# A change to a kernel

A Trainium2 kernel in Tile. Each change is traced through the code before it is run; then its result is given, and at the end why.

## The inputs

From the reference program:

~~~python
D_MODEL = 1024
BATCH = 1
SEQ = 512
DEPTH = 1
ATTN_GROUPS = ((128, 1), (512, 4), (2048, 16))
N_ATTN_GROUPS = len(ATTN_GROUPS)
HEADS_PER_GROUP = 6
ATTN_HEADS = N_ATTN_GROUPS * HEADS_PER_GROUP
HEAD_DIM = 64
ATTN_WIDTH = ATTN_HEADS * HEAD_DIM
ATTN_OUT_WIDTH = HEADS_PER_GROUP * HEAD_DIM
REL_BUCKETS = 32
REL_MAX_DISTANCE = 2048
POOL_WINDOWS = (2, 4, 8, 16)
POOL_WIDTH = D_MODEL
POOL_GROUP = POOL_WIDTH // len(POOL_WINDOWS)
SSD_INNER = D_MODEL
SSD_HEAD_DIM = 64
SSD_HEADS = SSD_INNER // SSD_HEAD_DIM
SSD_GROUPS = 2
SSD_STATE = 128
SSD_CONV = 4
SSD_CHUNK = 128
SSD_XBC = SSD_INNER + 2 * SSD_GROUPS * SSD_STATE
D_FF = 2816
FFN_CONV = 3
N_BRANCH = 3
NORM_EPS = 1e-6
IN_SPLIT_SIZES = (ATTN_WIDTH, ATTN_WIDTH, ATTN_WIDTH, POOL_WIDTH, SSD_INNER, SSD_XBC, SSD_HEADS, N_BRANCH * D_MODEL)
IN_WIDTH = sum(IN_SPLIT_SIZES)
kernel_name = "hybrid_gated_dilattn_pool_ssd_trunk"
~~~

The reference program's inputs, by name, type and shape:

~~~text
x: float32 [1, 512, 1024]
rel_bias: float32 [32, 18]
ln1_g: float32 [1, 1024]
w_in: float32 [1, 1024, 10128]
b_gate: float32 [1, 3072]
w_a: float32 [1, 384, 1024]
pool_w: float32 [1, 4, 256, 256]
pool_scale: float32 [1, 1024]
w_b: float32 [1, 1024, 1024]
ssd_conv_w: float32 [1, 4, 1536]
ssd_conv_b: float32 [1, 1536]
ssd_dt_bias: float32 [1, 16]
ssd_a_log: float32 [1, 16]
ssd_d: float32 [1, 16]
ssd_norm_w: float32 [1, 1024]
w_c: float32 [1, 1024, 1024]
w_o: float32 [1, 1024, 1024]
ln2_g: float32 [1, 1024]
ffn_w_up: float32 [1, 1024, 5632]
ffn_conv_w: float32 [1, 3, 5632]
ffn_conv_b: float32 [1, 5632]
ffn_w_down: float32 [1, 2816, 1024]
final_g: float32 [1024]
~~~

## The kernel

This version passes the check below. Parts that the changes do not touch are left out, as marked.

~~~python
import math
from contextlib import ExitStack
import numpy as np
import concourse.bass as bass
import concourse.tile as tile
from concourse import mybir
from concourse._compat import with_exitstack
F32 = mybir.dt.float32
F32R = mybir.dt.float32r
AF = mybir.ActivationFunctionType
OP = mybir.AluOpType
AX = mybir.AxisListType
P = 128
S = 512
D = 1024
KD = D // P
EPS = 1e-6
HEADS = 6
DH = 64
AW = 1152
GROUPS = ((128, 1), (512, 4), (2048, 16))
BUCKETS = 32
MAXDIST = 2048
NEG = -1e30
SH = 16
DFF = 2816
KF = DFF // P
C_Q, C_K, C_V = 0, AW, 2 * AW
C_POOL = 3 * AW
C_Z = C_POOL + D
C_XBC = C_Z + D
C_DT = C_XBC + 1536
C_GATE = C_DT + SH
R_OFF = (0, 384, 640)
R_LEN = (384, 256, 256)
R_ALL = 896
STEPS = (1, 1, 4)
def _bucket(dist):
    half = BUCKETS // 2
    if dist < half:
        return dist
    large = half + int(math.log(dist / half) / math.log(MAXDIST / half) * (BUCKETS - half))
    return min(large, BUCKETS - 1)
def _constants():
    eye = np.eye(P, dtype=np.float32)
    tri = np.triu(np.ones((P, P), np.float32))
    hot = np.zeros((BUCKETS + 1, R_ALL), np.float32)
    for (window, dil), off, n, zero, step in zip(GROUPS, R_OFF, R_LEN, (255, 127, 127), STEPS):
        for j in range(n):
            rel = (zero - j) // step
            if (zero - j) % step == 0 and 0 <= rel <= window // dil:
                hot[_bucket(rel * dil), off + j] = 1.0
            else:
                hot[BUCKETS, off + j] = NEG
    ramp = np.ones((4, 16), np.float32)
    for g in range(4):
        w = 2 << g
        for t in range(w):
            ramp[g, t] = w / (t + 1.0)
    return {"c_eye": eye, "c_tri": tri, "c_hot": hot, "c_ramp": ramp}
class Job:
    def __init__(self, parts, k, c, body):
        self.parts, self.k, self.c, self.body = parts, k, c, body
        self.raw = self.split = None
        self.late = self.short = False
@with_exitstack
def trunk(ctx: ExitStack, tc, out, x, rel_bias, ln1_g, w_in, b_gate, w_a, pool_w, pool_scale, w_b,
          ssd_conv_w, ssd_conv_b, ssd_dt_bias, ssd_a_log, ssd_d, ssd_norm_w, w_c, w_o, ln2_g,
          ffn_w_up, ffn_conv_w, ffn_conv_b, ffn_w_down, final_g, c_eye, c_tri, c_hot, c_ramp):
    nc = tc.nc
    act, dve, pool, pe, sp = nc.scalar, nc.vector, nc.gpsimd, nc.tensor, nc.sync
    x, w_in, w_a, w_b, w_c, w_o = x[0], w_in[0], w_a[0], w_b[0], w_c[0], w_o[0]
    w_up, w_down = ffn_w_up[0], ffn_w_down[0]
    out = out[0]
    cpool = ctx.enter_context(tc.tile_pool(name="const", bufs=1))
    rows = ctx.enter_context(tc.tile_pool(name="rows", bufs=1))
    wraw = ctx.enter_context(tc.tile_pool(name="wraw", bufs=2))
    wspl = ctx.enter_context(tc.tile_pool(name="wspl", bufs=2))
    upool = ctx.enter_context(tc.tile_pool(name="upool", bufs=1))
    big = ctx.enter_context(tc.tile_pool(name="big", bufs=NBIG))
    alp = ctx.enter_context(tc.tile_pool(name="alp", bufs=6))
    tiny = ctx.enter_context(tc.tile_pool(name="tiny", bufs=8))
    psum = ctx.enter_context(tc.tile_pool(name="psum", bufs=4, space=bass.MemoryType.PSUM))
    dram = ctx.enter_context(tc.tile_pool(name="dram", bufs=1, space=bass.MemoryType.DRAM))
    if ORDERED:
        ctx.enter_context(tc.manual_schedule(engines=ORDERED))
    def T(name, dt=F32, shape=(P, S)):
        return big.tile(list(shape), dt, name=name, tag="t")
    def A(name):
        return alp.tile([P, S], F32, name=name, tag="al")
    def MM(name):
        return psum.tile([P, S], F32, name=name, tag="mm")
    def SM(name):
        return psum.tile([P, S], F32, name=name, tag="sm")
    def small(name, shape, dt=F32):
        return tiny.tile(list(shape), dt, name=name, tag="tiny")
    eye = cpool.tile([P, P], F32, name="eye")
    tri = cpool.tile([P, P], F32, name="tri")
    ones = cpool.tile([P, P], F32, name="ones")
    waiting, running = [], []
    second = []
    def flush():
        while second:
            second.pop(0)()
    def step():
        flush()
        for it in list(running):
            try:
                next(it)
            except StopIteration:
                running.remove(it)
        if waiting:
            it = waiting.pop(0)
            running.append(it)
            try:
                next(it)
            except StopIteration:
                running.remove(it)
    def after(n, it):
        for _ in range(n):
            yield
        yield from it
    def finish():
        while waiting or running:
            step()
    def fetch(job, cuts=1):
        raw = job.raw = wraw.tile([P, job.k, job.c], F32, name="raw", tag="raw")
        at = 0
        for src in job.parts:
            n = src.shape[-1] // cuts
            for i in range(cuts):
                sp.dma_start(raw[:, :, at:at + n], src[:, :, i * n:(i + 1) * n])
                at += n
    def split(job, cuts=1, later=False, eng=None, halves=False):
        k, c = job.k, job.c
        h = wspl.tile([P, k, c], F32R, name="wh", tag="wh")
        l = wspl.tile([P, k, c], F32R, name="wl", tag="wl")
        w = c // cuts
        job.split = h, l
        def high(i):
            o = slice(i * w, (i + 1) * w)
            act.copy(h[:, :, o], job.raw[:, :, o])
        def low(i):
            o = slice(i * w, (i + 1) * w)
            (eng or dve).tensor_tensor(l[:, :, o], job.raw[:, :, o], h[:, :, o].bitcast(F32),
                                       OP.subtract)
        def lows():
            for i in range(cuts):
                low(i)
                yield
# ... lines 151 to 159 left out
        for _ in lows():
            pass
    def wsrc(w, k0, k1, c0, c1):
        return w[k0 * P:k1 * P, c0:c1].rearrange("(k p) c -> p k c", p=P)
    def mm3(ps, wh, wl, xh, xl, ks, first=True, last=True, flip=False):
        n, total = 0, 3 * len(ks)
        for a, b in ((wh, xh), (wh, xl), (wl, xh)):
            for k in ks:
                l, r = (b(k), a(k)) if flip else (a(k), b(k))
                pe.matmul(ps, l, r, start=first and n == 0, stop=last and n == total - 1)
                n += 1
    def chunk_a(ps, ws, j, xh, xl, ks, lo=0, hi=S, k0=0):
        wh, wl = ws
        mm3(ps[:, lo:hi], lambda k: wh[:, k0 + k, j * P:(j + 1) * P],
            lambda k: wl[:, k0 + k, j * P:(j + 1) * P],
            lambda k: xh(k)[:, lo:hi], lambda k: xl(k)[:, lo:hi], ks)
    def jobs_a(w, c0, count, xh, xl, nk, evac, width=256):
        per = width // P
        for i in range(0, count, per):
            def body(ws, i=i):
                for j in range(per):
                    ps = MM("pa")
                    chunk_a(ps, ws, j, xh, xl, range(nk))
                    evac(i + j, ps)
                    if nk > 4 or j % 2:
                        step()
            yield Job([wsrc(w, 0, nk, c0 + i * P, c0 + i * P + width)], nk, width, body)
    def jobs_b(parts_of, c, xh, xl, nk, evac, kstep=4, mk=None, blocks=range(4), tail=0,
               turn_over=False):
        acc = {}
        starts = list(range(0, nk, kstep))
        held = []
        def use(k0, k1, ws, tb):
            wh, wl = ws
            mm3(acc[tb][:, :c], lambda k: wh[:, k - k0, :], lambda k: wl[:, k - k0, :],
                lambda k: xh(k, tb), lambda k: xl(k, tb), range(k0, k1),
                k0 == 0, k1 == nk, flip=True)
        for n, k0 in enumerate(starts):
            k1 = min(nk, k0 + kstep)
            def body(ws, n=n, k0=k0, k1=k1):
                if n == 0:
                    for tb in blocks:
                        acc[tb] = (mk or MM)("pb")
                late = n >= len(starts) - tail
                if late:
                    held.append((k0, k1, ws))
                if late and n < len(starts) - 1:
                    return
                for tb in blocks:
                    for a in (held if late else [(k0, k1, ws)]):
                        use(*a, tb)
                    if k1 == nk:
                        evac(tb, acc[tb])
                    if tb % 2:
                        step()
            job = Job(parts_of(k0, k1), k1 - k0, c, body)
            job.short = len(blocks) < 4
            if turn_over and n == len(starts) - 1:
                job.late = True
                def body(ws, job=job, inner=body):
                    late_split.append(job.prepare(later=True))
                    inner(ws)
                job.body = body
            yield job
    def rstd_of(ss, cols, n):
        sq, v, r, t, r2 = (small(nme, [P, cols]) for nme in ("sq", "v", "r", "rt", "r2"))
        dve.tensor_scalar(v, ss, 1.0 / n, EPS, OP.mult, OP.add)
        act.activation(sq, v, AF.Sqrt)
        dve.reciprocal(r, sq)
        if cols == 1:
            dve.scalar_tensor_tensor(t, r, v, r, OP.mult, OP.mult)
        else:
            dve.tensor_mul(t, r, r)
            dve.tensor_mul(t, t, v)
        dve.tensor_scalar(t, t, -0.5, 1.5, OP.mult, OP.add)
        dve.tensor_mul(r2, t, r)
        return r2
    def squares(eng, src, ss):
        junk = T("junk")
        if eng is act:
            act.activation(junk, src, AF.Square, accum_out=ss)
        else:
            dve.scalar_tensor_tensor(junk, src, 1.0, src, OP.mult, OP.mult, accum_out=ss)
    def grow(src):
        g = rows.tile([P, D], F32, name="grow", tag="grow")
        sp.dma_start(g, src.partition_broadcast(P))
        return g
    def norm_turn(us, uh, ul, tb):
        for h in range(2):
            ps = SM("uT")
            for j in range(4):
                pe.transpose(ps[:, j * P:(j + 1) * P], us[h][:, j * P:(j + 1) * P], eye)
            pv = ps.rearrange("p (j t) -> p j t", j=4)
            hh = uh[:, 4 * h:4 * h + 4, tb * P:(tb + 1) * P]
            act.copy(hh, pv)
            dve.tensor_sub(ul[:, 4 * h:4 * h + 4, tb * P:(tb + 1) * P], pv, hh.bitcast(F32))
    def norm_early(t, g):
        ss, v0, xg = small("ss", [P, 1]), cpool.tile([P, 1], F32, name=f"v0_{len(V0)}"), T("xg")
        squares(act, t, ss)
        dve.tensor_scalar(v0, ss, 1.0 / D, EPS, OP.mult, OP.add)
        pool.tensor_tensor(xg, t, g[:, :S], OP.mult)
        V0.append(v0)
        return v0, xg
    def norm_late(t, g, v0, outs):
        ss, v, sq, r, rt = (small(n, [P, 1]) for n in ("ss", "v", "sq", "r", "rt"))
# ... lines 265 to 273 left out
        for o, src in outs(xg):
            dve.tensor_scalar(o, src, r, rt, OP.mult, OP.mult)
    V0 = []
    uh = upool.tile([P, KD, S], F32R, name="uh", tag="uh")
    ul = upool.tile([P, KD, S], F32R, name="ul", tag="ul")
    def uhk(k):
        return uh[:, k, :]
    def ulk(k):
        return ul[:, k, :]
    def columns(specs, name):
        total = sum(n for _, n in specs)
        r = T(name + "r")
        c = cpool.tile([P, total], F32, name=name)
        at, offs = 0, []
        for src, n in specs:
            sp.dma_start(r[at:at + n, :P], src)
            offs.append(at)
            at += n
        def turn():
            ps = SM(name + "p")
            pe.transpose(ps[:, :total], r[:total, :P], eye[:total, :total])
            dve.tensor_copy(c, ps[:, :total])
        return c, offs, turn
    bias = []
    def bias_rows():
# ... lines 299 to 302 left out
        sp.dma_start(hot[1][:BUCKETS + 1, :R_ALL - S], c_hot[:, S:])
        def part(tiles, lo, n):
            i = lo // S
            return tiles[i][:, lo - i * S:lo - i * S + n]
        def rows():
            rv = [T(f"rv{i}") for i in range(2)]
            rd = dram.tile([HEADS, R_ALL], F32, name="rdram")
# ... lines 310 to 332 left out
    def bias_of(g, h):
        if g == 0:
            return bias[h // 2][:, (h % 2) * 256:(h % 2) * 256 + 256]
        o = 256 * (g - 1) + (h % 2) * P
        return bias[3 + h // 2][:, o:o + P]
    def perm(ap, g):
        return ap if g == 0 else ap.rearrange("p (j r) -> p r j", r=4)
    def grouped(ap, g):
        return ap.rearrange("p (r j) -> p r j", r=4)[:, :, ::-1]
    def blocked(ap, g):
        return ap.rearrange("p (r j) -> p r j", r=4) if g == 0 else perm(ap, g)
    def plain(ap, g):
        return ap if g == 0 else ap.rearrange("p (r j) -> p r j", r=4)
    dtr = cpool.tile([P, 4, SH], F32, name="dtr")
    V, QK, OT, NM, LS = {}, {}, {}, {}, {}
    def v_jobs(g):
        extra = SH if g == 0 else 0
        def parts(k0, k1):
            c = C_V + 384 * g
            r = [wsrc(w_in, k0, k1, c, c + 384)]
            if extra:
                r.append(wsrc(w_in, k0, k1, C_DT, C_DT + SH))
            return r
        def evac(tb, ps):
            t = T(f"v{g}")
            (act.copy if tb % 2 else dve.tensor_copy)(t[:, :384], ps[:, :384])
            if extra:
                dve.tensor_copy(dtr[:, tb, :], ps[:, 384:400])
            if g == 0:
                V[g, tb] = t
                return
            if tb == 0:
                for n in range(4):
                    V[g, n] = T(f"vr{g}")
            for n in range(4):
                sp.dma_start(V[g, n][32 * tb:32 * tb + 32, :384], t[n:P:4, :384])
# ... lines 369 to 372 left out
            def body(ws, i=i):
                for j, which in enumerate("qk"):
                    ps = MM("pqk")
                    chunk_a(ps, ws, j, uhk, ulk, range(KD))
                    t = T(f"{which}{g}")
                    if which == "q":
                        act.mul(grouped(t, g), blocked(ps, g), 0.125)
                    else:
                        dve.tensor_copy(plain(t, g), perm(ps, g))
                    QK[which, g, i] = t
                    step()
            cq, ck = C_Q + 384 * g + i * P, C_K + 384 * g + i * P
            yield Job([wsrc(w_in, 0, KD, cq, cq + P), wsrc(w_in, 0, KD, ck, ck + P)], KD, 256, body)
    def attend(g):
        nm = cpool.tile([P, 4, HEADS], F32, name=f"nm{g}")
        ls = cpool.tile([P, 4, HEADS], F32, name=f"ls{g}")
# ... lines 389 to 453 left out
        def stats():
            for src, store, nme in ((nm, NM, "nmT"), (ls, LS, "lsT")):
                ps = SM("pst")
                for n in range(4):
                    pe.transpose(ps[:HEADS, n * P:(n + 1) * P], src[:, n, :], eye)
                t = T(nme)
                dve.tensor_copy(blocked(t[:HEADS], g), grouped(ps[:HEADS], g))
                store[g] = t
            return
            yield
        for c in range(3):
            for nb, bank in enumerate(banks):
                for hh in range(2):
                    waiting.append(item(2 * c + hh, nb, bank))
        waiting.append(after(2, stats()))
    AO = []
    def combine():
# ... lines 471 to 486 left out
        wd = dram.tile([3, HEADS, S], F32, name="wd")
# ... lines 488 to 501 left out
    def split_o(c):
        for g in (1, 2):
            dve.tensor_tensor(OT[0, c], OT[0, c], OT[g, c], OP.add)
        ah, al = T("ah", F32R), T("al", F32R)
        act.copy(ah, OT[0, c])
        AO.append((ah, al))
        yield
        dve.tensor_sub(al, OT[0, c], ah.bitcast(F32))
    ramp = cpool.tile([P, 4, 16], F32, name="ramp")
    DP, YB = {}, {}
    def pool_evac(m, ps):
        g = m // 2
        w = 2 << g
        u = T("pu")
        act.copy(u, ps)
        cur, sh = u, 1
        while sh < w:
            nxt = T("psw")
            pool.tensor_tensor(nxt[:, sh:], cur[:, sh:], cur[:, :S - sh], OP.add)
            pool.tensor_copy(nxt[:, :sh], cur[:, :sh])
            cur, sh = nxt, sh * 2
        pool.tensor_tensor(cur[:, :w], cur[:, :w], ramp[:, g, :w], OP.mult)
        def later():
            yield
            d = T("pd")
            dve.scalar_tensor_tensor(d, cur, 1.0 / w, u, OP.mult, OP.subtract)
            dh, dl = T("pdh", F32R), T("pdl", F32R)
            act.copy(dh, d)
            dve.tensor_sub(dl, d, dh.bitcast(F32))
            DP[m] = (dh, dl)
        running.append(later())
    def pool_out_job():
        def body(ws):
            for m in range(8):
                g, j = m // 2, m % 2
                ps = MM("ppw")
                chunk_a(ps, ws, j, lambda k: DP[2 * g + k][0], lambda k: DP[2 * g + k][1], range(2),
                        k0=2 * g)
                yh, yl = T("ybh", F32R), T("ybl", F32R)
                sc = col[:, o_ps + m:o_ps + m + 1]
                act.mul(yh, ps, sc)
                dve.scalar_tensor_tensor(yl, ps, sc, yh.bitcast(F32), OP.mult, OP.subtract)
                YB[m] = (yh, yl)
                if m % 4 == 3:
                    step()
        yield Job([pool_w[0].rearrange("g (k p) d -> p (g k) d", p=P)], 8, 256, body)
    XS, YT, Y = {}, {}, {}
    def xbc_evac(m, ps):
        t = T("xcv")
        act.activation(t, ps, AF.Identity, bias=col[:, o_cb + m:o_cb + m + 1],
                       scale=col[:, o_cw + 36 + m:o_cw + 36 + m + 1])
        for k in range(3):
            sh = 3 - k
            dve.scalar_tensor_tensor(t[:, sh:], ps[:, :S - sh],
                                     col[:, o_cw + 12 * k + m:o_cw + 12 * k + m + 1],
                                     t[:, sh:], OP.mult, OP.add)
        XS[m] = t
    n16 = 4 * SH
    cst = {}
    def ssd_prep():
        f = lambda nme: cst.setdefault(nme, cpool.tile([P, n16], F32, name=nme))
        b16 = cst["b16"] = cpool.tile([P, 3, SH], F32, name="b16")
        for i, src in enumerate((ssd_dt_bias, ssd_a_log, ssd_d)):
            sp.dma_start(b16[:, i, :], src[0].partition_broadcast(P))
        yield
        v4 = lambda t: t.rearrange("p (a b) -> p a b", a=4)
        bc = lambda i: b16[:, i, :].unsqueeze(1).to_broadcast([P, 4, SH])
        xx, t, u, s, zz, dtv, a = (f(nme) for nme in ("dtx", "dtt", "dtu", "dts", "dtz", "dtv", "dta"))
        dve.tensor_tensor(v4(xx), dtr, bc(0), OP.add)
        dve.scalar_tensor_tensor(t, xx, -1.0, xx, OP.mult, OP.max)
        act.activation(t, t, AF.Exp, scale=-1.0)
        act.activation(b16[:, 1, :], b16[:, 1, :], AF.Exp)
        yield
        dve.tensor_scalar(u, t, 2.0, None, OP.add)
        dve.reciprocal(u, u)
        dve.tensor_mul(s, t, u)
        dve.tensor_mul(zz, s, s)
        dve.tensor_scalar(u, zz, 2.0 / 17, 2.0 / 15, OP.mult, OP.add)
        for d in (13, 11, 9, 7, 5, 3, 1):
            dve.tensor_mul(u, u, zz)
            dve.tensor_scalar(u, u, 2.0 / d, None, OP.add)
        dve.tensor_mul(u, u, s)
        dve.scalar_tensor_tensor(dtv, xx, 0.0, u, OP.max, OP.add)
        dve.scalar_tensor_tensor(v4(a), v4(dtv), -1.0, bc(1), OP.mult, OP.mult)
        yield
        yield
        ps = SM("pcs")
        pe.matmul(ps[:, :n16], tri, a, start=True, stop=True)
        pe.matmul(ps[:, n16:2 * n16], ones, a, start=True, stop=True)
        acs, tot, dec, ea = (f(nme) for nme in ("acs", "tot", "dec", "ea"))
        dve.tensor_copy(acs, ps[:, :n16])
        dve.tensor_copy(tot, ps[:, n16:2 * n16])
        dve.tensor_tensor(dec, tot, acs, OP.subtract)
        act.activation(dec, dec, AF.Exp)
        act.activation(tot, tot, AF.Exp)
        act.activation(ea, acs, AF.Exp)
        yield
        pt = SM("pact")
        for c in range(4):
            pe.transpose(pt[:SH, c * P:(c + 1) * P], acs[:, c * SH:(c + 1) * SH], eye)
        at = T("acst")
        dve.tensor_copy(at[:SH], pt[:SH])
        ad = cst["ad"] = dram.tile([SH, S], F32, name="ad")
        sp.dma_start(ad, at[:SH])
    def hb(t, c, h0, n=8):
        return t[:, c * SH + h0:c * SH + h0 + n].unsqueeze(2).to_broadcast([P, n, DH])
    def h3(t):
        return t.rearrange("p (h d) -> p h d", h=8)
    btok, prev, done = {}, {}, set()
    def btok_item(gi):
        ps = SM("pbt")
        for c in range(4):
            pe.transpose(ps[:, c * P:(c + 1) * P], XS[8 + gi][:, c * P:(c + 1) * P], eye)
        t = btok[gi] = T("btok")
        act.copy(t, ps)
        return
        yield
    def ssd_item(c, gi):
        cs = slice(c * P, (c + 1) * P)
        dtv, acs, dec, tot, ea, b16, ad = (cst[n] for n in ("dtv", "acs", "dec", "tot", "ea", "b16", "ad"))
        als = []
        for q in range(2):
            al = A("al")
            h0 = 8 * gi + 4 * q
            sp.dma_start(al.rearrange("p (h l) -> p h l", h=4), ad[h0:h0 + 4, cs].partition_broadcast(P))
            als.append(al)
        ps = SM("pxs")
        for j in range(4):
            pe.transpose(ps[:, j * P:(j + 1) * P], XS[4 * gi + j][:, cs], eye)
        xc, y = T("xc"), T("y")
        dve.tensor_tensor(h3(xc), h3(ps), hb(dtv, c, 8 * gi), OP.mult)
        dve.tensor_tensor(h3(y), h3(ps), b16[:, 2, 8 * gi:8 * gi + 8].unsqueeze(2)
                          .to_broadcast([P, 8, DH]), OP.mult)
        Y[c, gi] = y
        pcb = SM("pcb")
        pe.matmul(pcb[:, :P], XS[8 + gi][:, cs], XS[10 + gi][:, cs], start=True, stop=True)
        cbt = T("cbt", F32, (P, P))
        dve.tensor_tensor(cbt, pcb[:, :P], tri, OP.mult)
        if c < 3:
            xd = T("xd")
            pool.tensor_tensor(h3(xd), h3(xc), hb(dec, c, 8 * gi), OP.mult)
        yield
        for q in range(2):
            a3 = als[q].rearrange("p (h l) -> p h l", h=4)
            for j in range(4):
                i = c * SH + 8 * gi + 4 * q + j
                dve.tensor_scalar(a3[:, j, :], a3[:, j, :], acs[:, i:i + 1], 0.0, OP.subtract, OP.min)
            act.activation(als[q], als[q], AF.Exp)
        yield
        for q in range(2):
            a3 = als[q].rearrange("p (h l) -> p h l", h=4)
            dve.tensor_tensor(a3, a3, cbt.unsqueeze(1).to_broadcast([P, 4, P]), OP.mult)
        yield
        if c and c < 3:
            nw = T("st")
            pool.tensor_tensor(h3(nw), h3(prev[gi]), hb(tot, c, 8 * gi), OP.mult)
        yield
        py = SM("py")
        for q in range(2):
            for j in range(4):
                o = (4 * q + j) * DH
                pe.matmul(py[:, o:o + DH], als[q][:, j * P:(j + 1) * P], xc[:, o:o + DH],
                          start=True, stop=True)
        if c:
            po = SM("pyo")
            pe.matmul(po, XS[10 + gi][:, cs], prev[gi], start=True, stop=True)
            t = T("yo")
            dve.tensor_tensor(h3(t), h3(po), hb(ea, c, 8 * gi), OP.mult)
        dve.tensor_tensor(y, y, py, OP.add)
        if c:
            pool.tensor_tensor(y, y, t, OP.add)
        done.add((c, gi))
        if c < 3:
            pst = SM("pst")
            pe.matmul(pst, btok[gi][:, cs], xd, start=True, stop=True)
            if c == 0:
                nw = T("st")
                act.copy(nw, pst)
            else:
                dve.tensor_tensor(nw, nw, pst, OP.add)
            prev[gi] = nw
    def ssd_start():
        for m in (8, 9, 0, 1, 2, 3, 10, 4, 5, 6, 7, 11):
            act.activation(XS[m], XS[m], AF.Silu)
        for gi in range(2):
            waiting.append(btok_item(gi))
        for c, gi, gap in SSD_ORDER:
            waiting.append(ssd_item(c, gi))
            for _ in range(gap):
                waiting.append(iter(()))
        for c in range(3):
            waiting.append(split_o(c))
    ssg = cpool.tile([P, 8], F32, name="ssg")
    def z_jobs(gi):
        def evac(tb, ps):
            t = T("zs")
            act.activation(t, ps, AF.Silu)
            assert (tb, gi) in done
            y = Y[tb, gi]
            dve.tensor_tensor(y, y, t, OP.mult)
            squares(act, y, ssg[:, 4 * gi + tb:4 * gi + tb + 1])
        return jobs_b(lambda k0, k1: [wsrc(w_in, k0, k1, C_Z + S * gi, C_Z + S * gi + S)], S,
                      lambda k, tb: uh[:, k, tb * P:(tb + 1) * P],
                      lambda k, tb: ul[:, k, tb * P:(tb + 1) * P], KD, evac)
    def y_norm(gi):
        g = cst["norm_w"]
        r = rstd_of(ssg[:, 4 * gi:4 * gi + 4], 4, S)
        for tb in range(4):
            y = Y[tb, gi]
            dve.scalar_tensor_tensor(y, y, r[:, tb:tb + 1], g[:, gi * S:(gi + 1) * S],
                                     OP.mult, OP.mult)
        yield
        yield
        for j in range(4):
            ps = SM("pyt")
            for tb in range(4):
                pe.transpose(ps[:, tb * P:(tb + 1) * P], Y[tb, gi][:, j * P:(j + 1) * P], eye)
            yh, yl = T("yth", F32R), T("ytl", F32R)
            act.copy(yh, ps)
            dve.tensor_sub(yl, ps, yh.bitcast(F32))
            YT[4 * gi + j] = (yh, yl)
            if j % 2:
                yield
    MG, MH, SG = {}, {}, {}
    def gate_jobs(b, lo=0, hi=8):
        def evac(m, ps):
            s = SG[b, lo + m] = T("sg")
            o = o_bg + 8 * b + lo + m
            act.activation(s, ps, AF.Sigmoid, bias=col[:, o:o + 1])
        return jobs_a(w_in, C_GATE + b * D + lo * P, hi - lo, uhk, ulk, KD, evac)
    def branch_jobs(b, w, parts, nk, last=False):
        def evac(m, ps):
            s = SG[b, m]
            dve.tensor_tensor(s, s, ps, OP.mult)
            if m not in MG:
                MG[m] = s
                return
            (dve if last else pool).tensor_tensor(MG[m], MG[m], s, OP.add)
            if last:
                h, l = T("mgh", F32R), T("mgl", F32R)
                act.copy(h, MG[m])
                dve.tensor_sub(l, MG[m], h.bitcast(F32))
                MH[m] = (h, l)
        return jobs_a(w, 0, 8, lambda k: parts[k][0], lambda k: parts[k][1], nk, evac,
                      width=256 if nk > 4 else 512)
    X1 = {}
    nxt = {}
    late, late_split = [], []
    def load_x1():
        nxt["g2"] = grow(ln2_g[0])
        for tb in range(4):
            for h in range(2):
                t = X1[tb, h] = T("x1")
                sp.dma_start(t, x[tb * P:(tb + 1) * P, h * S:(h + 1) * S])
    def wo_jobs(pair, h):
        def evac(tb, ps):
            t = X1[tb, h]
            dve.tensor_tensor(t, t, ps, OP.add)
            if h == 0:
                nxt[tb] = norm_early(t, nxt["g2"])
                return
            if "uh" not in nxt:
                nxt["uh"] = upool.tile([P, KD, S], F32R, name="uh2", tag="uh")
                nxt["ul"] = upool.tile([P, KD, S], F32R, name="ul2", tag="ul")
            v0, xg0 = nxt[tb]
            us = [T("u0"), T("u1")]
            it = norm_late(t, nxt["g2"], v0, lambda xg1: ((us[0], xg0), (us[1], xg1)))
            next(it)
            def rest():
                next(it, None)
                yield
                norm_turn(us, nxt["uh"], nxt["ul"], tb)
            if pair == 0:
                r = rest()
                next(r)
                running.append(after(1, r))
            elif tb == 2:
                r2 = rest()
                next(r2)
                late.append(r2)
            else:
                late.append(rest())
                late_split.pop(0)()
        return jobs_b(lambda k0, k1: [wsrc(w_o, k0, k1, h * S, h * S + S)], S,
                      lambda k, tb: MH[k][0][:, tb * P:(tb + 1) * P],
                      lambda k, tb: MH[k][1][:, tb * P:(tb + 1) * P], KD, evac,
                      blocks=(2 * pair, 2 * pair + 1), turn_over=pair == 1 and h == 1)
    ACTS = {}
    ff = {}
    def ff_cols():
        ff["c0"], (ff["w0"],), t0 = columns([
            (ffn_conv_w[0].rearrange("k (c p) -> (k c) p", p=P)[0:128], 128)], "fcol0")
        ff["c1"], (ff["w1"], ff["b"]), t1 = columns([
            (ffn_conv_w[0].rearrange("k (c p) -> (k c) p", p=P)[128:132], 4),
            (ffn_conv_b[0].rearrange("(c p) -> c p", p=P), 44)], "fcol1")
        def turn():
            yield
            yield
            t0()
            t1()
        running.append(turn())
    def fw(k, m):
        i = 44 * k + m
        return ff["c0"][:, i:i + 1] if i < 128 else ff["c1"][:, i - 128:i - 127]
    HC = {}
    def up_evac(m, ps):
        t = HC[m] = T("hc")
        act.activation(t, ps, AF.Identity, bias=ff["c1"][:, ff["b"] + m:ff["b"] + m + 1], scale=fw(2, m))
        for k in range(2):
            sh = 2 - k
            dve.scalar_tensor_tensor(t[:, sh:], ps[:, :S - sh], fw(k, m), t[:, sh:], OP.mult, OP.add)
        if m < KF:
            act.activation(t, t, AF.Silu)
            return
        a = HC[m - KF]
        pool.tensor_tensor(a, a, t, OP.mult)
        def later():
            yield
            h, l = T("fh", F32R), T("fl", F32R)
            act.copy(h, a)
            dve.tensor_sub(l, a, h.bitcast(F32))
            ACTS[m - KF] = (h, l)
        running.append(later())
    def up_jobs():
        held = []
        def opening(job, half):
            def body(ws):
                uh2, ul2 = nxt["uh"], nxt["ul"]
                low = job.prepare(later=True) if half == 0 else None
                if half == 0:
                    next(late[1])
                pss = [MM("pu") for _ in range(2)]
                def product(a, b, i):
                    for j in range(2):
                        for k in range(KD):
                            pe.matmul(pss[j][:, :256], a[:, k, j * P:(j + 1) * P], b[:, k, :256],
                                      start=i + k == 0, stop=i == 2 and k == KD - 1)
                product(ws[0], uh2, 0)
                product(ws[0], ul2, 1)
                next(late.pop(0), None)
                if low:
                    low()
                product(ws[1], uh2, 2)
                for j in range(2):
                    held.append((ws, j, pss[j], KF * half + j))
                if half == 0:
                    return
                for n, (ws_, j, ps, m) in enumerate(held):
                    chunk_a(ps, ws_, j, lambda k: uh2[:, k, :], lambda k: ul2[:, k, :], range(KD), 256, S)
                    if n == 1:
                        job.prepare()
                    up_evac(m, ps)
                    step()
            return body
        for p in range(KF // 2):
            for half in range(2):
                def body(ws, p=p, half=half):
                    uh2, ul2 = nxt["uh"], nxt["ul"]
                    for j in range(2):
                        ps = MM("pu")
                        chunk_a(ps, ws, j, lambda k: uh2[:, k, :], lambda k: ul2[:, k, :], range(KD))
                        up_evac(KF * half + 2 * p + j, ps)
                        step()
                c = half * DFF + p * 256
                job = Job([wsrc(w_up, 0, KD, c, c + 256)], KD, 256, body)
                if p == 0:
                    job.late = True
                    job.body = opening(job, half)
                yield job
    fin = {}
    def down_jobs(h):
        def evac(tb, ps):
            t = X1[tb, h]
            dve.tensor_tensor(t, t, ps, OP.add)
            if h == 0:
                fin[tb] = norm_early(t, fin["g"])
                return
            v0, xg0 = fin[tb]
            for _ in norm_late(t, fin["g"], v0, lambda xg1: ((xg1, xg1), (xg0, xg0))):
                xg1 = _
            for i, o in ((1, xg1), (0, xg0)):
                sp.dma_start(out[tb * P:(tb + 1) * P, i * S:(i + 1) * S], o)
        return jobs_b(lambda k0, k1: [wsrc(w_down, k0, k1, h * S, h * S + S)], S,
                      lambda k, tb: ACTS[k][0][:, tb * P:(tb + 1) * P],
                      lambda k, tb: ACTS[k][1][:, tb * P:(tb + 1) * P], KF, evac,
                      mk=(MM, SM)[h], tail=2 if h else 0)
    class Call:
        def __init__(self, fn):
            self.fn = fn
    def program():
        yield from jobs_a(w_in, C_POOL, 8, uhk, ulk, KD, pool_evac)
        yield Call(lambda: waiting.append(rows_of_bias()))
        yield from gate_jobs(1)
        yield from pool_out_job()
        yield from branch_jobs(1, w_b, YB, 8)
        for g in range(3):
            yield from v_jobs(g)
            yield from qk_jobs(g)
            yield Call(lambda g=g: attend(g))
            if g == 0:
                yield Call(lambda: waiting.insert(5, ssd_prep()))
        yield Call(lambda: waiting.append(combine()))
        yield from jobs_a(w_in, C_XBC, 12, uhk, ulk, KD, xbc_evac)
        for i, job in enumerate(gate_jobs(0)):
            if i == 0:
                job.body = lambda ws, inner=job.body: (ssd_start(), inner(ws))
            yield job
        yield Call(lambda: cst.setdefault("norm_w", grow(ssd_norm_w[0])))
        many = {"a": branch_jobs(0, w_a, AO, 3), "g": gate_jobs(2),
                "Z": z_jobs(0), "z": z_jobs(1)}
        for token in MIX:
            if token in many:
                yield next(many[token])
            else:
                yield Call(lambda i=int(token): waiting.append(y_norm(i)))
        yield Call(finish)
        yield from branch_jobs(2, w_c, YT, 8, last=True)
        yield Call(load_x1)
        for pair in range(2):
            for h in range(2):
                yield from wo_jobs(pair, h)
            if pair == 0:
                yield Call(ff_cols)
        yield from up_jobs()
        yield Call(lambda: fin.setdefault("g", grow(final_g)))
        yield Call(finish)
        yield from down_jobs(0)
        yield from down_jobs(1)
    jobs = list(program())
    weights = [j for j in jobs if isinstance(j, Job)]
    xin, warm = {}, small("warm", [P, 1])
    dve.memset(ones, 1.0)
    dve.memset(warm, 1.0)
    act.activation(warm, warm, AF.Sqrt)
    first = [MM("pa") for _ in range(4)]
    def warm_up(n):
        for i in range(n):
            pe.matmul(first[3][:, :P], ones, ones, start=True, stop=True)
    def load_x(tb):
        for h in range(2):
            t = xin[tb, h] = T("xin")
            sp.dma_start(t, x[tb * P:(tb + 1) * P, h * S:(h + 1) * S])
    load_x(0)
    g8, g1 = T("g8"), cpool.tile([P, KD], F32, name="g1")
    sp.dma_start(g8[:KD, :P], ln1_g[0].rearrange("(k p) -> k p", p=P))
    sp.dma_start(eye, c_eye)
    load_x(1)
    fetch(weights[0], 2)
    fetch(weights[1])
    load_x(2)
    load_x(3)
    sp.dma_start(ramp, c_ramp.partition_broadcast(P))
    col, (o_cw, o_cb, o_bg, o_ps), turn = columns([
        (ssd_conv_w[0].rearrange("k (c p) -> (k c) p", p=P), 48),
        (ssd_conv_b[0].rearrange("(c p) -> c p", p=P), 12),
        (b_gate[0].rearrange("(c p) -> c p", p=P), 24),
        (pool_scale[0].rearrange("(c p) -> c p", p=P), 8)], "col")
    sp.dma_start(tri, c_tri)
    rows_of_bias = bias_rows()
    def row_squares(tb, ss, n=1, eng=dve):
        for i in range(n):
            squares(act, xin[tb + i, 0], ss[:, i:i + 1])
            squares(eng, xin[tb + i, 1], ss[:, n + i:n + i + 1])
        dve.tensor_tensor(ss[:, :n], ss[:, :n], ss[:, n:2 * n], OP.add)
        return ss[:, :n]
    def x_block(tb, k):
        return xin[tb, k // 4][:, (k % 4) * P:(k % 4 + 1) * P]
    def turned(k, lo, ps):
        hh = uh[:, k, lo:lo + 256]
        act.mul(hh, ps, g1[:, k:k + 1])
        dve.scalar_tensor_tensor(ul[:, k, lo:lo + 256], ps, g1[:, k:k + 1], hh.bitcast(F32),
                                 OP.mult, OP.subtract)
    def begin(n, lo, hi, between=lambda early: None):
        wh, wl = weights[n].split
        order = [(wh, uh, 0)]
# ... lines 977 to 992 left out
    def bank(k):
        return banks[k % 4][:, (k // 4) * 256:(k // 4) * 256 + 256]
    def turn_scale(tb, k):
        pe.matmul(bank(k)[:, tb * P:(tb + 1) * P], x_block(tb, k), diag[tb][:, :P], start=True, stop=True)
    for tb in range(2):
# ... lines 998 to 1013 left out
    for tb in (2, 3):
# ... lines 1015 to 1022 left out
    def turns(early):
        if not early:
            return
        for k in range(4):
            banks[k] = SM("uT")
        for k in range(KD):
            for tb in range(2):
                pe.transpose(bank(k)[:, tb * P:(tb + 1) * P], x_block(2 + tb, k), eye)
        for k in range(KD):
            turned(k, 256, bank(k))
# ... lines 1033 to 1040 left out
    for job in jobs:
        if not isinstance(job, Job):
            job.fn()
            continue
        flush()
        if n >= 2:
            def prepare(n=n, later=False):
                low = None
                if n + 1 < len(weights) and weights[n + 1].split is None:
                    if later or weights[n].short or not HALVES[0] <= n < HALVES[1]:
                        low = split(weights[n + 1], later=True)
                    else:
                        split(weights[n + 1], 2, halves=True)
                def rest():
                    for _ in low or ():
                        pass
                    for m in (n + 2, n + 3):
                        if m < len(weights) and weights[m].raw is None:
                            fetch(weights[m])
                if later:
                    return rest
                rest()
            if job.late:
                job.prepare = prepare
            else:
                prepare()
            job.body(job.split)
        n += 1
    finish()
from concourse.engine_type import EngineType
ORDERED = {EngineType.PE, EngineType.Activation, EngineType.DVE, EngineType.Pool}
NBIG = 59
HALVES = 0, 34
MIX = "gggZZ0gzz1aa"
SSD_ORDER = ((0, 0, 1), (1, 0, 1), (0, 1, 1), (2, 0, 1), (1, 1, 1), (3, 0, 1), (2, 1, 1), (3, 1, 1))
WARM = 12
_INS = ['x', 'rel_bias', 'ln1_g', 'w_in', 'b_gate', 'w_a', 'pool_w', 'pool_scale', 'w_b',
        'ssd_conv_w', 'ssd_conv_b', 'ssd_dt_bias', 'ssd_a_log', 'ssd_d', 'ssd_norm_w', 'w_c',
        'w_o', 'ln2_g', 'ffn_w_up', 'ffn_conv_w', 'ffn_conv_b', 'ffn_w_down', 'final_g']
def kernel(**inputs):
    import concourse.bacc as _bacc
    from concourse.bass_utils import run_bass_kernel_spmd as _run
    nc = _bacc.Bacc("TRN2", target_bir_lowering=False, num_devices=1, dynamic_dma_scratch_size=1024)
    arrays, args = {}, {}
    def put(name, a):
        a = np.ascontiguousarray(a)
        arrays[f"in_{name}_dram"] = a
        args[name] = nc.dram_tensor(f"in_{name}_dram", a.shape, mybir.dt.from_np(a.dtype),
                                    kind="ExternalInput").ap()
# ... lines 1090 to 1093 left out
    o = nc.dram_tensor("out_0_dram", (1, S, D), F32, kind="ExternalOutput").ap()
# ... lines 1095 to 1099 left out
~~~

## The check

Each version is built for the chip and then run in the instruction-level simulator with its race detector on. The run must end, and the outputs must be finite and agree with the reference within bounds. A version can fail by a data race, a semaphore race, a deadlock, NaN or inf, wrong values, a read of memory that it has not written, or a refusal by the build. The simulator fills memory that was never written with NaN and refuses most reads of bytes that still belong to an earlier tile. Tile gives a tile its slot at its first write; tiles of one tag take their slots in the order in which the code first writes them, while other ready work may be reordered; a deadlock over slots is found when the kernel is built.

## Change 1, to the kernel above

~~~diff
--- before.py
+++ after.py
@@ -79,6 +79,7 @@
     upool = ctx.enter_context(tc.tile_pool(name="upool", bufs=1))
     big = ctx.enter_context(tc.tile_pool(name="big", bufs=NBIG))
     alp = ctx.enter_context(tc.tile_pool(name="alp", bufs=6))
+    ypool = ctx.enter_context(tc.tile_pool(name="ypool", bufs=2))
     tiny = ctx.enter_context(tc.tile_pool(name="tiny", bufs=8))
     psum = ctx.enter_context(tc.tile_pool(name="psum", bufs=4, space=bass.MemoryType.PSUM))
     dram = ctx.enter_context(tc.tile_pool(name="dram", bufs=1, space=bass.MemoryType.DRAM))
@@ -547,7 +548,12 @@
         yield Job([pool_w[0].rearrange("g (k p) d -> p (g k) d", p=P)], 8, 256, body)
     XS, YT, Y = {}, {}, {}
     def xbc_evac(m, ps):
-        t = T("xcv")
+        if m < 8:
+            if m % 4 == 0:
+                Y[m // 4] = ypool.tile([P, 4, S], F32, name="xs", tag="xs")
+            t = Y[m // 4][:, m % 4, :]
+        else:
+            t = T("xcv")
         act.activation(t, ps, AF.Identity, bias=col[:, o_cb + m:o_cb + m + 1],
                        scale=col[:, o_cw + 36 + m:o_cw + 36 + m + 1])
         for k in range(3):
@@ -560,10 +566,16 @@
     cst = {}
     def ssd_prep():
         f = lambda nme: cst.setdefault(nme, cpool.tile([P, n16], F32, name=nme))
-        b16 = cst["b16"] = cpool.tile([P, 3, SH], F32, name="b16")
-        for i, src in enumerate((ssd_dt_bias, ssd_a_log, ssd_d)):
+        b16 = cpool.tile([P, 2, SH], F32, name="b16")
+        for i, src in enumerate((ssd_dt_bias, ssd_a_log)):
             sp.dma_start(b16[:, i, :], src[0].partition_broadcast(P))
-        yield
+        dr, gr = T("dr"), T("gr")
+        sp.dma_start(dr[:8, S - 2:], ssd_d[0].rearrange("(c h) -> c h", h=2))
+        sp.dma_start(gr[:8, :P], ssd_norm_w[0].rearrange("(c p) -> c p", p=P))
+        yield
+        dve.tensor_copy(dr[:8, :P].rearrange("p (h d) -> p h d", h=2),
+                        dr[:8, S - 2:].unsqueeze(2).to_broadcast([8, 2, DH]))
+        dgc = cst["dgc"] = cpool.tile([P, 16], F32, name="dgc")
         v4 = lambda t: t.rearrange("p (a b) -> p a b", a=4)
         bc = lambda i: b16[:, i, :].unsqueeze(1).to_broadcast([P, 4, SH])
         xx, t, u, s, zz, dtv, a = (f(nme) for nme in ("dtx", "dtt", "dtu", "dts", "dtz", "dtv", "dta"))
@@ -588,21 +600,26 @@
         ps = SM("pcs")
         pe.matmul(ps[:, :n16], tri, a, start=True, stop=True)
         pe.matmul(ps[:, n16:2 * n16], ones, a, start=True, stop=True)
-        acs, tot, dec, ea = (f(nme) for nme in ("acs", "tot", "dec", "ea"))
+        for i, r in enumerate((dr, gr)):
+            pe.transpose(ps[:, 2 * n16 + 8 * i:2 * n16 + 8 * i + 8], r[:8, :P], eye[:8, :8])
+        dve.tensor_copy(dgc, ps[:, 2 * n16:2 * n16 + 16])
+        acs, tot, dec = (f(nme) for nme in ("acs", "tot", "dec"))
         dve.tensor_copy(acs, ps[:, :n16])
         dve.tensor_copy(tot, ps[:, n16:2 * n16])
         dve.tensor_tensor(dec, tot, acs, OP.subtract)
         act.activation(dec, dec, AF.Exp)
         act.activation(tot, tot, AF.Exp)
-        act.activation(ea, acs, AF.Exp)
         yield
         pt = SM("pact")
         for c in range(4):
             pe.transpose(pt[:SH, c * P:(c + 1) * P], acs[:, c * SH:(c + 1) * SH], eye)
-        at = T("acst")
+        at, et = T("acst"), T("east")
         dve.tensor_copy(at[:SH], pt[:SH])
         ad = cst["ad"] = dram.tile([SH, S], F32, name="ad")
         sp.dma_start(ad, at[:SH])
+        act.activation(et[:SH], pt[:SH], AF.Exp)
+        ed = cst["ed"] = dram.tile([SH, S], F32, name="ed")
+        sp.dma_start(ed, et[:SH])
     def hb(t, c, h0, n=8):
         return t[:, c * SH + h0:c * SH + h0 + n].unsqueeze(2).to_broadcast([P, n, DH])
     def h3(t):
@@ -618,21 +635,25 @@
         yield
     def ssd_item(c, gi):
         cs = slice(c * P, (c + 1) * P)
-        dtv, acs, dec, tot, ea, b16, ad = (cst[n] for n in ("dtv", "acs", "dec", "tot", "ea", "b16", "ad"))
+        dtv, acs, dec, tot, ad, ed = (cst[n] for n in ("dtv", "acs", "dec", "tot", "ad", "ed"))
         als = []
         for q in range(2):
             al = A("al")
             h0 = 8 * gi + 4 * q
             sp.dma_start(al.rearrange("p (h l) -> p h l", h=4), ad[h0:h0 + 4, cs].partition_broadcast(P))
             als.append(al)
+        if c:
+            ea = T("ea")
+            for i in range(2):
+                h0 = 8 * gi + i
+                sp.dma_start(ea[DH * i:DH * i + DH].rearrange("p (j l) -> p j l", j=4),
+                             ed[h0:h0 + 8 - i:2, cs].partition_broadcast(DH))
         ps = SM("pxs")
         for j in range(4):
             pe.transpose(ps[:, j * P:(j + 1) * P], XS[4 * gi + j][:, cs], eye)
-        xc, y = T("xc"), T("y")
+        xc = T("xc")
         dve.tensor_tensor(h3(xc), h3(ps), hb(dtv, c, 8 * gi), OP.mult)
-        dve.tensor_tensor(h3(y), h3(ps), b16[:, 2, 8 * gi:8 * gi + 8].unsqueeze(2)
-                          .to_broadcast([P, 8, DH]), OP.mult)
-        Y[c, gi] = y
+        y = Y[gi][:, :, cs]
         pcb = SM("pcb")
         pe.matmul(pcb[:, :P], XS[8 + gi][:, cs], XS[10 + gi][:, cs], start=True, stop=True)
         cbt = T("cbt", F32, (P, P))
@@ -657,19 +678,23 @@
             pool.tensor_tensor(h3(nw), h3(prev[gi]), hb(tot, c, 8 * gi), OP.mult)
         yield
         py = SM("py")
-        for q in range(2):
-            for j in range(4):
-                o = (4 * q + j) * DH
-                pe.matmul(py[:, o:o + DH], als[q][:, j * P:(j + 1) * P], xc[:, o:o + DH],
-                          start=True, stop=True)
+        for j in range(4):
+            for i in range(2):
+                o, lo = (2 * j + i) * DH, (2 * j + i) % 4 * P
+                pe.matmul(py[DH * i:DH * i + DH, j * P:(j + 1) * P], xc[:, o:o + DH],
+                          als[j // 2][:, lo:lo + P], start=True, stop=True)
+        by_j = lambda t: t.rearrange("p (j l) -> p j l", j=4)
         if c:
             po = SM("pyo")
-            pe.matmul(po, XS[10 + gi][:, cs], prev[gi], start=True, stop=True)
-            t = T("yo")
-            dve.tensor_tensor(h3(t), h3(po), hb(ea, c, 8 * gi), OP.mult)
-        dve.tensor_tensor(y, y, py, OP.add)
-        if c:
-            pool.tensor_tensor(y, y, t, OP.add)
+            for j in range(4):
+                pe.matmul(po[:, j * P:(j + 1) * P], prev[gi][:, j * P:(j + 1) * P], XS[10 + gi][:, cs],
+                          start=True, stop=True)
+            dve.tensor_tensor(ea, po, ea, OP.mult)
+            dve.tensor_tensor(ea, ea, py, OP.add)
+        for j in range(4):
+            m = 4 * gi + j
+            dve.scalar_tensor_tensor(y[:, j, :], y[:, j, :], cst["dgc"][:, m:m + 1],
+                                     by_j(ea if c else py)[:, j, :], OP.mult, OP.add)
         done.add((c, gi))
         if c < 3:
             pst = SM("pst")
@@ -691,37 +716,49 @@
                 waiting.append(iter(()))
         for c in range(3):
             waiting.append(split_o(c))
-    ssg = cpool.tile([P, 8], F32, name="ssg")
+    SQ = {0: [], 1: []}
     def z_jobs(gi):
-        def evac(tb, ps):
+        def evac(j, ps):
             t = T("zs")
             act.activation(t, ps, AF.Silu)
-            assert (tb, gi) in done
-            y = Y[tb, gi]
-            dve.tensor_tensor(y, y, t, OP.mult)
-            squares(act, y, ssg[:, 4 * gi + tb:4 * gi + tb + 1])
-        return jobs_b(lambda k0, k1: [wsrc(w_in, k0, k1, C_Z + S * gi, C_Z + S * gi + S)], S,
-                      lambda k, tb: uh[:, k, tb * P:(tb + 1) * P],
-                      lambda k, tb: ul[:, k, tb * P:(tb + 1) * P], KD, evac)
+            running.append(gated(gi, j, t))
+        return jobs_a(w_in, C_Z + S * gi, 4, uhk, ulk, KD, evac)
+    def gated(gi, j, z):
+        yield
+        while (3, gi) not in done:
+            yield
+        y = Y[gi][:, j, :]
+        dve.tensor_tensor(y, y, z, OP.mult)
+        sq = T("sq")
+        act.activation(sq, y, AF.Square)
+        yield
+        SQ[gi].append(sq)
+        if len(SQ[gi]) > 1:
+            (dve if len(SQ[gi]) == 4 else pool).tensor_tensor(SQ[gi][0], SQ[gi][0], sq, OP.add)
     def y_norm(gi):
-        g = cst["norm_w"]
-        r = rstd_of(ssg[:, 4 * gi:4 * gi + 4], 4, S)
+        while len(SQ[gi]) < 4:
+            yield
+        ps = SM("pss")
         for tb in range(4):
-            y = Y[tb, gi]
-            dve.scalar_tensor_tensor(y, y, r[:, tb:tb + 1], g[:, gi * S:(gi + 1) * S],
-                                     OP.mult, OP.mult)
-        yield
-        yield
+            pe.matmul(ps[:, tb:tb + 1], SQ[gi][0][:, tb * P:(tb + 1) * P], ones[:, :1],
+                      start=True, stop=True)
+        r = rstd_of(ps[:, :4], 4, S)
+        dg = T("dg")
+        dve.tensor_tensor(dg.rearrange("p (b t) -> p b t", b=4), eye.unsqueeze(1).to_broadcast([P, 4, P]),
+                          r.unsqueeze(2).to_broadcast([P, 4, P]), OP.mult)
+        yield
+        ps = SM("prb")
+        pe.matmul(ps, ones, dg, start=True, stop=True)
         for j in range(4):
-            ps = SM("pyt")
-            for tb in range(4):
-                pe.transpose(ps[:, tb * P:(tb + 1) * P], Y[tb, gi][:, j * P:(j + 1) * P], eye)
+            y, m = Y[gi][:, j, :], 4 * gi + j
+            dve.scalar_tensor_tensor(y, y, cst["dgc"][:, 8 + m:9 + m], ps, OP.mult, OP.mult)
             yh, yl = T("yth", F32R), T("ytl", F32R)
-            act.copy(yh, ps)
-            dve.tensor_sub(yl, ps, yh.bitcast(F32))
-            YT[4 * gi + j] = (yh, yl)
+            act.copy(yh, y)
+            YT[m] = (yh, yl)
             if j % 2:
                 yield
+                for q in (m - 1, m):
+                    dve.tensor_sub(YT[q][1], Y[gi][:, q % 4, :], YT[q][0].bitcast(F32))
     MG, MH, SG = {}, {}, {}
     def gate_jobs(b, lo=0, hi=8):
         def evac(m, ps):
@@ -787,6 +824,7 @@
                       lambda k, tb: MH[k][1][:, tb * P:(tb + 1) * P], KD, evac,
                       blocks=(2 * pair, 2 * pair + 1), turn_over=pair == 1 and h == 1)
     ACTS = {}
+    wide = []
     ff = {}
     def ff_cols():
         ff["c0"], (ff["w0"],), t0 = columns([
@@ -817,10 +855,13 @@
         pool.tensor_tensor(a, a, t, OP.mult)
         def later():
             yield
-            h, l = T("fh", F32R), T("fl", F32R)
+            k = m - KF
+            if k == 0:
+                wide.extend(ypool.tile([P, 4, S], F32R, name=n, tag="xs") for n in ("fh", "fl"))
+            h, l = (t[:, k, :] for t in wide) if k < 4 else (T("fh", F32R), T("fl", F32R))
             act.copy(h, a)
             dve.tensor_sub(l, a, h.bitcast(F32))
-            ACTS[m - KF] = (h, l)
+            ACTS[k] = (h, l)
         running.append(later())
     def up_jobs():
         held = []
@@ -906,7 +947,6 @@
             if i == 0:
                 job.body = lambda ws, inner=job.body: (ssd_start(), inner(ws))
             yield job
-        yield Call(lambda: cst.setdefault("norm_w", grow(ssd_norm_w[0])))
         many = {"a": branch_jobs(0, w_a, AO, 3), "g": gate_jobs(2),
                 "Z": z_jobs(0), "z": z_jobs(1)}
         for token in MIX:
@@ -1069,7 +1109,7 @@
     finish()
 from concourse.engine_type import EngineType
 ORDERED = {EngineType.PE, EngineType.Activation, EngineType.DVE, EngineType.Pool}
-NBIG = 59
+NBIG = 52
 HALVES = 0, 34
 MIX = "gggZZ0gzz1aa"
 SSD_ORDER = ((0, 0, 1), (1, 0, 1), (0, 1, 1), (2, 0, 1), (1, 1, 1), (3, 0, 1), (2, 1, 1), (3, 1, 1))
~~~

### Trace

1. The diff, in order.
- `ypool`: 2 buffers, tag "xs", [P,4,S].
- `xbc_evac`: m 0..7 write slices of `Y[m // 4]`; m 8..11 keep tag "t".
- `ssd_prep`: `b16` loses a row; `dr`, `gr`, `dgc` are new; two transposes go into the `pcs` bank; `ea` moves to DRAM tile `ed`.
- `ssd_item`: `ea` comes by DMA; `py` and `po` become channel-major; y is updated in place.
- `z_jobs`, `gated`, `y_norm`: channel-major gating, sums of squares by matmul.
- `up_evac`: the first four `fh`/`fl` pairs go to `ypool`.
- The `norm_w` call is removed; `NBIG` goes from 59 to 52.

2. SBUF space. Per partition: weights 16 KiB raw + 32 KiB split, `upool` 32, `rows` 4, `alp` 12. `big` goes from 118 to 104, and `ypool` adds 16: 216 KiB = 221184 bytes. Visible constants: eye, tri and ones 1536, `col` 368, fcol 704, `dtr` 256, `nm`/`ls` 576, `ramp` 256, `g1` 32, v0 32, ten 256-byte `f` tiles 2560, `b16` 128, `dgc` 64. That is 6512, plus about 128 for `tiny`: 227824. The Trainium skill's SBUF page gives 224 KiB active; less the kernel's 1024-byte scratch leaves 228352. About 500 bytes remain, somewhat less with padding. Net growth is 2048 − 288 = 1760 bytes. Left-out lines may hold small constants, so this fits on what is printed, narrowly.

3. `ssd_prep` inputs. `ssd_d[0]` has 16 values; "(c h)" with h=2 gives [8,2] in `dr[:8, 510:]`. The copy writes `dr[:8, :128]`, disjoint from its source. `gr[:8, :128]` is filled from 1024 norm weights. Both transposes take [8,128] to [128,8], into `ps` columns 128..135 and 136..143, beyond the two 64-column matmuls. Does a later start clear earlier results? By the Trainium skill's PSUM page `first_mm` clears bits, not data, and nothing accumulates here. `dgc[p, m]` is D of head 2m + p//64; column 8+m is the norm weight of channel 128m+p.

4. `ed`. `et[:SH]` is the Exp of `pt[:SH]`, rows are heads, columns tokens. In `ssd_item` with gi=1, i=1: h0=9, the slice is `ed[9:16:2]`, heads 9, 11, 13, 15. For i=0 it is 8, 10, 12, 14. Each gives [4,128], broadcast to 64 partitions at 0 and 64, so both halves of `ea` are written before use. Head 8gi+2j+i matches channel block 4gi+j, half i. No remaining line uses `cst["ea"]`, `cst["norm_w"]` or `b16[:, 2`.

5. `py`. The matmul has stationary `xc[:, o:o + DH]` (128×64) and moving `als[j // 2][:, lo:lo + P]`. For j=0,i=0: o=0, als[0], lo=0. For j=1,i=1: head 3, lo=384, als[0]. For j=3,i=1: head 7, o=448, als[1], lo=384. The output is out[d, l] = sum over s, the transpose of the former product. Partitions 64..127 are column tile 64, a legal start by the TensorE page; the two halves lie in different quadrants. `po[:, j*P..]` is `prev` block transposed against C: [channel, token], all 512 columns covered.

6. In-place y. `Y[gi][:, :, cs]` is also the x that `pxs` transposes. Could another item read overwritten x? Item (c, gi) touches only columns `cs`, transposes them in its first part, and overwrites them in its last. `btok_item` and `pcb` read XS[8..11], separate tiles. The result is y = x·D + (ea·po + py), or with c=0 x·D + py. Each DVE instruction has at most one PSUM input: `(ea, po, ea)`, `(ea, ea, py)`, and the last reads `py` only for c=0.

7. Gating order. `jobs_a` for z gives two jobs of two blocks, matching ZZ and zz in `MIX`. Step count: ssd items start at about step 3, every second step, and take five parts. (3,0) ends near 17, (3,1) near 21; Z runs in 15..18, zz in 21..24. `gated` spins on `(3, gi) not in done`, and the items always advance, so `finish` ends. `SQ` reaches length 4 in the same resume that issues the last add, so `y_norm` never reads a partial sum.

8. `y_norm`. The matmul of SQ[:, 128 tokens] against `ones[:, :1]` gives [token, 1] over 512 channels; `rstd_of` divides by S=512, as formerly. `dg[p, b, t]` = eye·r[p,b], and ones-transposed times `dg` broadcasts r over every channel partition in token order. `scalar_tensor_tensor(y, y, dgc, ps)` has one PSUM input. `prb` lives across a yield in tag "sm" with four banks; by then (step 22 on) the ssd items have finished, so little competes. `ytl` is written after the yield, and for j=3 one resume later: can w_c read it first? `yield Call(finish)` stands before `branch_jobs(2, ...)` and drains the generator.

9. `up_evac`. `later` for m=22 (k=0) runs first, because `running` keeps order, so `wide` exists before k=1..3. The third and fourth "xs" tiles need Y[0] and Y[1] released; their last reads are the `tensor_sub` in `y_norm`, earlier in every queue. The dtype is F32R of equal size, written by ACT and DVE.

10. Slots of tag "t" with 52. At the feed-forward: X1 8, ACTS 36, leaving 8; formerly 8+44 left 7. In the down pass there are also 4 `xg` and about 2 transients: 50. At the SSD mix near step 17: MG 8, gate 0 8, gate 2 6, OT 9, XS about 3, btok and states 3, item tiles 7, zs 3: about 47. Later 8 YT per group arrive as OT, items and zs leave: about 43. `ea` takes one slot in each item with `c` > 0, and `yo` is gone.

11. The attention phase gets no relief except in the XBC overlap, where 8 XS leave the tag. Visible holders around group 2: MG 8, bias up to 6, V 8, QK up to 12, OT 6, NM/LS 4, at most about 44 plus transients in `attend`. `dr` and `gr` live only early, in group 0's phase. The body of `attend` is left out, so this count stays partly open; nothing printed exceeds 52.

12. Weighing. Layout, head indices and sums agree with the former arithmetic, and no race is seen under tracked accesses. The riskiest access is the in-place overwrite of x in `Y[gi][:, :, cs]`, closed by `y = Y[gi][:, :, cs]` being private to its chunk and transposed first. What remains is slot pressure in the left-out attention and the narrow byte total. The forecast is a pass.

Verdict before the run: it passes the check (chance of passing: 77 in 100).

### Result

The version passed the check.

## Why change 1 passed

A near version deadlocked:

~~~text
DeadlockException: Deadlock detected!
Tile raw_7205 (needed by I-7206, InstDMACopy from kernel.py::133) is waiting for a slot of tag 'raw' (without tag= or offset=, a tile's tag is its name) of pool 'wraw' (bufs=2); all of that tag's slots are held by raw_7059, raw_7129.
[cut]
~~~

From that version to this one:

~~~diff
--- before.py
+++ after.py
@@ -825,4 +825,5 @@
                       blocks=(2 * pair, 2 * pair + 1), turn_over=pair == 1 and h == 1)
     ACTS = {}
+    wide = []
     ff = {}
     def ff_cols():
@@ -855,8 +856,11 @@
         def later():
             yield
-            h, l = T("fh", F32R), T("fl", F32R)
+            k = m - KF
+            if k == 0:
+                wide.extend(ypool.tile([P, 4, S], F32R, name=n, tag="xs") for n in ("fh", "fl"))
+            h, l = (t[:, k, :] for t in wide) if k < 4 else (T("fh", F32R), T("fl", F32R))
             act.copy(h, a)
             dve.tensor_sub(l, a, h.bitcast(F32))
-            ACTS[m - KF] = (h, l)
+            ACTS[k] = (h, l)
         running.append(later())
     def up_jobs():
~~~

The place where the near version runs out is the end of `up_jobs`, in tag "t" of `big`, where `NBIG = 52`. In the near version every `ACTS` pair takes two "t" slots. The 22 pairs make 44, and the eight `X1` tiles stay live for `down_jobs`, so 52 are needed, the last `l` included. The last `a` must also live until `dve.tensor_sub(l, a, h.bitcast(F32))` reads it, and that instruction is the first write of the last `l`. The demand is 53: `l` waits for a slot while nothing held can be freed before `l` is written.

The message names `raw` rather than "t". Likely chain: DVE stands at that subtraction, the splits queued behind it never finish reading `raw_7059` and `raw_7129`, and the DMA into `raw_7205` has no slot.

The line that prevents this is `h, l = (t[:, k, :] for t in wide) if k < 4 else (T("fh", F32R), T("fl", F32R))`. Four pairs move to tag "xs", so the same moment needs 8 + 36 + 1 = 45 slots. The two `wide` tiles can take slots because `Y[0]` and `Y[1]` have had their last reads in `y_norm`. The deciding rule, that a tile needs a free slot of its tag at first write, comes from the check's text and the message.

On a chip. No chip run of this version is shown, and a pass in the simulator leaves that open.

The trace in hindsight. The forecast was right. Step 10 decided it: `X1` 8 plus `ACTS` 36 leaves 8 of 52, and the old kernel's 8 + 44 left 7 of 59. It did not add the source tile `a`, which makes 45, still safe. Step 9 closed the other half, the release of both "xs" slots before `wide` is written. Step 12 ranked the in-place overwrite of x and the attention slots above this place; the near version broke in the pool count instead. Step 11 and the constants in step 2 rested partly on left-out lines; the pass settles both the attention slots and the narrow byte total for the build. Step 10's SSD-mix counts were estimates, and the run raises no objection.

To carry over. When a change shrinks a pool's `bufs`, count the peak live tiles of that tag in every phase, among them the end of the longest-lived accumulation, including the source tile that must outlive the first write of the last result.
